# Mixer output projection split into three row groups with a re-interleaved step order, and single-operand column sums in the convolution layer norm

A Trainium2 kernel in Tile, reviewed for correctness before it was run.

## The reference

~~~python
import jax, jax.numpy as jnp
from jax import lax
import numpy as np
D_MODEL = 1024
BATCH = 1
SEQ = 512
DEPTH = 2
DEC_BATCH = 8
DEC_SEQ = 1
PAST_LEN = 1024
PAGE_SIZE = 128
RET_HEADS = 4
RET_DK = 64
RET_DV = 128
RET_CHUNK = 128
ATT_HEADS = 4
KV_HEADS = 2
HEAD_DIM = 64
WINDOW = 128
ATT_BLOCK = 128
CONV_CH = 256
CONV_K = 31
FFN_DIM = 2816
EPS = 1e-6
NEG_INF = -1e30
SPLITS = (RET_HEADS * RET_DK, RET_HEADS * RET_DK, RET_HEADS * RET_DV, RET_HEADS * RET_DV,
          ATT_HEADS * HEAD_DIM, KV_HEADS * HEAD_DIM, KV_HEADS * HEAD_DIM, 2 * CONV_CH)
IN_DIM = sum(SPLITS)
MIX_DIM = RET_HEADS * RET_DV + ATT_HEADS * HEAD_DIM + CONV_CH
kernel_name = 'hymba_style_retention_swa_conformer_step'
def rms_norm(x, g):
    xf = x.astype(jnp.float32)
    y = xf * lax.rsqrt(jnp.mean(xf * xf, axis=-1, keepdims=True) + EPS)
    return (y * g.astype(jnp.float32)).astype(x.dtype)
def layer_norm(x, g, b):
    xf = x.astype(jnp.float32)
    mu = jnp.mean(xf, axis=-1, keepdims=True)
    var = jnp.mean(jnp.square(xf - mu), axis=-1, keepdims=True)
    y = (xf - mu) * lax.rsqrt(var + EPS) * g.astype(jnp.float32) + b.astype(jnp.float32)
    return y.astype(x.dtype)
def swiglu_ffn(x, wg, wu, wd):
    return (jax.nn.silu(x @ wg) * (x @ wu)) @ wd
def retention_log_decay():
    return jnp.log1p(-jnp.exp2(-5.0 - jnp.arange(RET_HEADS, dtype=jnp.float32)))
def alibi_slopes():
    return jnp.exp2(-8.0 * (jnp.arange(ATT_HEADS, dtype=jnp.float32) + 1.0) / ATT_HEADS)
def retention(q, k, v, s0):
    B, L = q.shape[:2]
    c = RET_CHUNK if L % RET_CHUNK == 0 else L
    n = L // c
    lg = retention_log_decay()
    pos = jnp.arange(c, dtype=jnp.float32)
    diff = pos[:, None] - pos[None, :]
    inner_decay = jnp.where(diff >= 0, jnp.exp(lg[:, None, None] * jnp.maximum(diff, 0.0)), 0.0)
    q_decay = jnp.exp(lg[:, None] * (pos + 1.0))
    k_decay = jnp.exp(lg[:, None] * (c - 1.0 - pos))
    chunk_decay = jnp.exp(lg * c)
    def to_chunks(t):
        return t.astype(jnp.float32).reshape(B, n, c, RET_HEADS, t.shape[-1]).transpose(1, 0, 3, 2, 4)
    qc = to_chunks(q)
    kc = to_chunks(k * (RET_DK ** -0.5))
    vc = to_chunks(v)
    def step(s, inp):
        qi, ki, vi = inp
        a = jnp.einsum('bhid,bhjd->bhij', qi, ki) * inner_decay
        o = (jnp.einsum('bhij,bhjv->bhiv', a, vi)
             + jnp.einsum('bhid,bhdv->bhiv', qi, s) * q_decay[:, :, None])
        s = s * chunk_decay[:, None, None] + jnp.einsum('bhjd,bhjv->bhdv', ki * k_decay[:, :, None], vi)
        return s, o
    s_final, o = lax.scan(step, s0.astype(jnp.float32), (qc, kc, vc))
    o = o.transpose(1, 0, 3, 2, 4).reshape(B, L, RET_HEADS, RET_DV)
    return o, s_final
def swa_attention(q, k, v, k_buf, v_buf, sinks, base_pos):
    B, L = q.shape[:2]
    P = k_buf.shape[1]
    G = ATT_HEADS // KV_HEADS
    k_all = jnp.concatenate([k_buf.astype(k.dtype), k], axis=1)
    v_all = jnp.concatenate([v_buf.astype(v.dtype), v], axis=1)
    bq = ATT_BLOCK if L % ATT_BLOCK == 0 else L
    nb = L // bq
    kidx = jnp.arange(nb)[:, None] * bq + jnp.arange(bq + P)[None, :]
    kb = jnp.take(k_all, kidx, axis=1)
    vb = jnp.take(v_all, kidx, axis=1)
    qb = q.reshape(B, nb, bq, KV_HEADS, G, HEAD_DIM)
    s = jnp.einsum('bnqhgd,bnshd->bnhgqs', qb, kb).astype(jnp.float32)
    qpos = base_pos + jnp.arange(L).reshape(nb, bq)
    kpos = base_pos - P + kidx
    dist = qpos[:, :, None] - kpos[:, None, :]
    valid = (dist >= 0) & (dist < WINDOW) & (kpos[:, None, :] >= 0)
    slopes = alibi_slopes().reshape(KV_HEADS, G)
    bias = -slopes[None, :, :, None, None] * dist[:, None, None].astype(jnp.float32)
    s = jnp.where(valid[:, None, None], s + bias, NEG_INF)
    sink = jnp.broadcast_to(sinks.astype(jnp.float32).reshape(KV_HEADS, G)[None, None, :, :, None, None],
                            s.shape[:-1] + (1,))
    p = jax.nn.softmax(jnp.concatenate([s, sink], axis=-1), axis=-1)[..., :-1]
    o = jnp.einsum('bnhgqs,bnshd->bnqhgd', p.astype(v.dtype), vb).reshape(B, L, ATT_HEADS * HEAD_DIM)
    return o, k_all[:, -WINDOW:], v_all[:, -WINDOW:]
def conformer_conv(a, gate, buf, w, b, ln_g, ln_b, pw):
    u = a * jax.nn.sigmoid(gate)
    u_all = jnp.concatenate([buf.astype(u.dtype), u], axis=1)
    y = lax.conv_general_dilated(u_all, w[:, None, :].astype(u.dtype), (1,), 'VALID',
                                 dimension_numbers=('NWC', 'WIO', 'NWC'),
                                 feature_group_count=CONV_CH) + b
    y = jax.nn.silu(layer_norm(y, ln_g, ln_b))
    return y @ pw, u_all[:, -(CONV_K - 1):]
def layer(x, ret_s, k_buf, v_buf, conv_buf, base_pos, p):
    B, L, _ = x.shape
    x = x + 0.5 * swiglu_ffn(rms_norm(x, p['ffn1_norm']), p['ffn1_wg'], p['ffn1_wu'], p['ffn1_wd'])
    h = rms_norm(x, p['mix_norm'])
    z = h @ p['w_in']
    rq, rk, rv, rg, aq, ak, av, cu = jnp.split(z, np.cumsum(SPLITS)[:-1].tolist(), axis=-1)
    o_r, ret_new = retention(rq.reshape(B, L, RET_HEADS, RET_DK), rk.reshape(B, L, RET_HEADS, RET_DK),
                             rv.reshape(B, L, RET_HEADS, RET_DV), ret_s)
    o_r = rms_norm(o_r, p['ret_norm_g']).astype(x.dtype).reshape(B, L, RET_HEADS * RET_DV) * jax.nn.silu(rg)
    q = rms_norm(aq.reshape(B, L, ATT_HEADS, HEAD_DIM), p['q_norm_g']) * (HEAD_DIM ** -0.5)
    k = rms_norm(ak.reshape(B, L, KV_HEADS, HEAD_DIM), p['k_norm_g'])
    v = av.reshape(B, L, KV_HEADS, HEAD_DIM)
    o_a, k_new, v_new = swa_attention(q, k, v, k_buf, v_buf, p['sinks'], base_pos)
    ca, cg = jnp.split(cu, 2, axis=-1)
    o_c, conv_new = conformer_conv(ca, cg, conv_buf, p['conv_w'], p['conv_b'], p['conv_ln_g'],
                                   p['conv_ln_b'], p['conv_pw'])
    y = jnp.concatenate([o_r, o_a.astype(x.dtype), o_c.astype(x.dtype)], axis=-1) @ p['w_out']
    x = x + y
    x = x + 0.5 * swiglu_ffn(rms_norm(x, p['ffn2_norm']), p['ffn2_wg'], p['ffn2_wu'], p['ffn2_wd'])
    return x, ret_new, k_new, v_new, conv_new
def setup_inputs(seed: int = 0) -> dict:
    key = jax.random.key(seed)
    ks = iter(jax.random.split(key, 32))
    f32 = jnp.float32
    def nrm(shape, scale):
        return jax.random.normal(next(ks), shape, f32) * scale
    def gain(shape):
        return 1.0 + nrm(shape, 0.1)
    swa_buf = min(WINDOW, PAST_LEN)
    return {
        'x_prompt': nrm((BATCH, SEQ, D_MODEL), 1.0),
        'x_sample': nrm((DEC_BATCH, DEC_SEQ, D_MODEL), 1.0),
        'state_ret': nrm((DEPTH, DEC_BATCH, RET_HEADS, RET_DK, RET_DV), 0.5),
        'cache_k_win': nrm((DEPTH, DEC_BATCH, swa_buf, KV_HEADS, HEAD_DIM), 1.0),
        'cache_v_win': nrm((DEPTH, DEC_BATCH, swa_buf, KV_HEADS, HEAD_DIM), 1.0),
        'state_conv': nrm((DEPTH, DEC_BATCH, CONV_K - 1, CONV_CH), 0.5),
        'ffn1_norm': gain((DEPTH, D_MODEL)),
        'ffn1_wg': nrm((DEPTH, D_MODEL, FFN_DIM), D_MODEL ** -0.5),
        'ffn1_wu': nrm((DEPTH, D_MODEL, FFN_DIM), D_MODEL ** -0.5),
        'ffn1_wd': nrm((DEPTH, FFN_DIM, D_MODEL), FFN_DIM ** -0.5),
        'mix_norm': gain((DEPTH, D_MODEL)),
        'w_in': nrm((DEPTH, D_MODEL, IN_DIM), D_MODEL ** -0.5),
        'ret_norm_g': gain((DEPTH, RET_HEADS, RET_DV)),
        'q_norm_g': gain((DEPTH, HEAD_DIM)),
        'k_norm_g': gain((DEPTH, HEAD_DIM)),
        'sinks': nrm((DEPTH, ATT_HEADS), 0.5),
        'conv_w': nrm((DEPTH, CONV_K, CONV_CH), CONV_K ** -0.5),
        'conv_b': nrm((DEPTH, CONV_CH), 0.02),
        'conv_ln_g': gain((DEPTH, CONV_CH)),
        'conv_ln_b': nrm((DEPTH, CONV_CH), 0.02),
        'conv_pw': nrm((DEPTH, CONV_CH, CONV_CH), CONV_CH ** -0.5),
        'w_out': nrm((DEPTH, MIX_DIM, D_MODEL), MIX_DIM ** -0.5),
        'ffn2_norm': gain((DEPTH, D_MODEL)),
        'ffn2_wg': nrm((DEPTH, D_MODEL, FFN_DIM), D_MODEL ** -0.5),
        'ffn2_wu': nrm((DEPTH, D_MODEL, FFN_DIM), D_MODEL ** -0.5),
        'ffn2_wd': nrm((DEPTH, FFN_DIM, D_MODEL), FFN_DIM ** -0.5),
    }
def reference(x_prompt, x_sample, state_ret, cache_k_win, cache_v_win, state_conv,
              ffn1_norm, ffn1_wg, ffn1_wu, ffn1_wd, mix_norm, w_in, ret_norm_g, q_norm_g, k_norm_g,
              sinks, conv_w, conv_b, conv_ln_g, conv_ln_b, conv_pw, w_out,
              ffn2_norm, ffn2_wg, ffn2_wu, ffn2_wd):
    B = x_prompt.shape[0]
    dt = x_prompt.dtype
    hp, hs = x_prompt, x_sample
    ret_p, ret_s, kp, ks_, vp, vs, cp, cs = [], [], [], [], [], [], [], []
    for l in range(DEPTH):
        p = dict(ffn1_norm=ffn1_norm[l], ffn1_wg=ffn1_wg[l], ffn1_wu=ffn1_wu[l], ffn1_wd=ffn1_wd[l],
                 mix_norm=mix_norm[l], w_in=w_in[l], ret_norm_g=ret_norm_g[l], q_norm_g=q_norm_g[l],
                 k_norm_g=k_norm_g[l], sinks=sinks[l], conv_w=conv_w[l], conv_b=conv_b[l],
                 conv_ln_g=conv_ln_g[l], conv_ln_b=conv_ln_b[l], conv_pw=conv_pw[l], w_out=w_out[l],
                 ffn2_norm=ffn2_norm[l], ffn2_wg=ffn2_wg[l], ffn2_wu=ffn2_wu[l], ffn2_wd=ffn2_wd[l])
        hp, r1, k1, v1, c1 = layer(
            hp,
            jnp.zeros((B, RET_HEADS, RET_DK, RET_DV), jnp.float32),
            jnp.zeros((B, WINDOW, KV_HEADS, HEAD_DIM), dt),
            jnp.zeros((B, WINDOW, KV_HEADS, HEAD_DIM), dt),
            jnp.zeros((B, CONV_K - 1, CONV_CH), dt),
            0, p)
        hs, r2, k2, v2, c2 = layer(hs, state_ret[l], cache_k_win[l], cache_v_win[l], state_conv[l],
                                   PAST_LEN, p)
        ret_p.append(r1); ret_s.append(r2)
        kp.append(k1); ks_.append(k2)
        vp.append(v1); vs.append(v2)
        cp.append(c1); cs.append(c2)
    return (hp, hs, jnp.stack(ret_p), jnp.stack(ret_s), jnp.stack(kp), jnp.stack(ks_),
            jnp.stack(vp), jnp.stack(vs), jnp.stack(cp), jnp.stack(cs))
_drawn_inputs = setup_inputs
def setup_inputs(seed=0):
    import zlib
    import numpy as np
    out = dict(_drawn_inputs(seed))
    spreads = {}
    factors = {'q_norm_g': 3.873, 'sinks': 8.0, 'conv_b': 3.648, 'conv_ln_b': 7.222}
    for name, (base, spread) in spreads.items():
        noise = np.random.default_rng([zlib.crc32(name.encode()), seed]).standard_normal(out[name].shape)
        drawn = base * np.exp(spread * noise) if base else spread * noise
        out[name] = __import__('jax').numpy.asarray(drawn.astype(out[name].dtype))
    for name, factor in factors.items():
        out[name] = (out[name] * factor).astype(out[name].dtype)
    return out
~~~

## The kernel before

This version passed the check below.

Parts that the change does not touch are left out, as marked.

~~~python
import math
from contextlib import ExitStack
import numpy as np
import concourse.bass as bass
import concourse.tile as tile
from concourse import mybir
from concourse._compat import with_exitstack
F32 = mybir.dt.float32
F32R = mybir.dt.float32r
AF = mybir.ActivationFunctionType
ALU = mybir.AluOpType
AX = mybir.AxisListType
DEPTH, D, SEQ, NB = 2, 1024, 512, 8
KD = D // 128
NT = SEQ + NB
HN = NT // 2
FFN = 2816
NF = FFN // 128
PAIRED = (5, 6, 7, 9, 10, 11, 13, 14, 15, 17, 18, 20, 21)
GROUPS = ((0, 8, True), (8, 16, True), (16, 22, False))
JP = 4
CK = 31
EPS = 1e-6
UNIT = 2 * NT
CT = 8
PC = JP * 128
PRODUCTS = ("a11", "s1", "s2", "a12", "s3", "s4", "a22")
LNEXP, SILU = "natural_log_exp_and_others", "silu_and_others"
P_OFF, P_COLS = {}, 0
for _n, _w in (
    ("ffn1_norm", KD), ("mix_norm", KD), ("ffn2_norm", KD), ("ret_g", 4), ("q_g", 1), ("k_g", 1),
    ("sinks", 4), ("sink32", 1), ("conv_w", 2 * CK), ("conv_b", 2), ("ln_g", 2), ("ln_b", 2),
):
    P_OFF[_n] = P_COLS
    P_COLS += _w
C_OFF, C_COLS = {}, 0
for _n, _w in (
    ("ident", 128), ("kdec", 4), ("cd", 2), ("gs", 2), ("bias", 1024), ("decT", 512), ("qdec", 256), ("bias32", 128),
    ("blk64", 128),
):
    C_OFF[_n] = C_COLS
    C_COLS += _w
C_MIX = C_OFF["bias"]
def shape_constants():
    c = np.zeros((128, C_COLS), np.float64)
    def put(name, a):
        a = np.asarray(a, np.float64)
        a = a.reshape(a.shape[0], -1)
        c[: a.shape[0], C_OFF[name] : C_OFF[name] + a.shape[1]] = a
    h = np.arange(4)
    lg = np.log1p(-np.exp2(-5.0 - h))
    slope = np.exp2(-2.0 * (h + 1.0))
    p = np.arange(128)
    put("ident", np.eye(128))
    j, i = p[:, None, None], p[None, None, :]
    put("decT", np.where(i >= j, 0.125 * np.exp(-lg[None, [0, 2, 1, 3], None] * (j + 1)), 0.0))
    head = 2 * np.arange(2)[None, :] + (p // 64)[:, None]
    put("qdec", np.exp(lg[head][:, :, None] * (i + 1)))
    put("kdec", 0.125 * np.exp(lg[None, :] * (127 - p[:, None])))
    put("cd", np.exp(lg[head] * 128))
    put("gs", np.exp(lg[head]))
    dist = p[:, None, None] + 128 - np.arange(256)[None, None, :]
    put("bias", np.where((dist >= 0) & (dist < 128), -slope[None, :, None] * dist, -1e30))
    r = np.arange(32)
    put("bias32", -slope[r // 8][:, None] * ((128 - p) % 128)[None, :])
    put("blk64", ((p // 64)[:, None] == (p // 64)[None, :]) / 64.0)
    return c.astype(np.float32)
ORDER = """
CG0 al nrm h nrm pw l nrm pw h nrm l nrm CG0 rd RK0 CG0 CA0 h RK0 l CA1 CA0 h CG0 t l t t t CG1 t h t l t t t t CA1 t
RV1 h CG1 t CG1 l t t t t RV2 h t t RV1 l t t t t RV3 t RV1 h t RV2 l t t t t t RK1 h l t RV3 RV2 t ts ts RV1 RK1 t h
l RV2 RV1 RK1 RK1 RV2 RQ0 RK1 CG1 t t t t RQ0 t t h t l t t t t RQ1 RV3 RV0 h RQ1 qr l t t t t t RG0 t h t RV0 l t t t
RG0 t t RV0 AQ0 h t RG0 l t t t t AQ1 h AQ0 l t t RV0 h RV3 AQ1 RV3 RV0 t ri2 t AQ1 rv ri0 rv AQ1 RK0 cv ri0 AQ0 AQ0
rl AK0 AQ1 cv ri2 AQ1 rs0 cv RK0 rs0 AQ1 l h rs1 AV0 l rs1 AK0 AK0 RG1 h AK0 AV0 l AV0 rm RG1 h RG1 l AQ0 rm rm cv AQ0
RG2 AQ0 cv qs cv RG3 h RG2 cv l RG2 cv h RG3 AV0 RG3 cv AV0 RK0 kv cv kv cv kv AK0 l AK0 ri2 AK0 AK0 ri0 ri2 s1 ri0 n0
n2 s1 n1 n0 n3 s0 n3 n2 s0 n0 n1 n0 s3 s1 g0 n2 s1 n1 n2 g0 s1 n1 g2 n3 g1 s1 g1 g0 n3 g3 s0 s1 sa s2 g2 s3 g1 g3 s3
s1 s1 g2 g3 s0 s0 s1 sa a0 s3 s3 s2 a1 sa a0 s2 sa a2 a1 h s2 s2 l s3 a2 a3 s3 sa s3 a3 h sa s0 l s3 sa s0 s3 s0 sa s0
s2 a4 s0 s2 a5 a4 a6 a5 sa h s2 a6 a7 s2 s2 b0 l h l b1 b0 b0 b1 b0 b0 b2 h b0 b1 b1 b2 b1 b2 b1 b2 b3 l b4 h b3 b3 l
b2 b3 b5 b4 b3 b2 b4 b3 b4 b6 h b5 b5 l b4 b5 b7 a7 b6 b5 b4 b5 b6 b6 b7 b6 b7 b6 b7 b7 b7
""".split()
START = "x0 h0 x1 s0 s1 h1 x2 x3 s2 h2 x4 s3 x5 s4 h3 x6 s5 x7 s6 s7 c2".split()
OUT = dict(a=("R0", "R1", "R2", "R3"), b=("A0", "A1", "C0", "C1"))
def ffn_steps():
    steps = [("hidden", f) for f in range(NF)]
    for n, g in reversed(list(enumerate(GROUPS))):
        steps.insert(min(g[1] + 1, NF), ("down", n))
    return steps
def ffn_tiles(first, gate, up):
    return [(o, k) for k in range(KD) for o in (gate, up)] if first else [(o, k) for o in (gate, up) for k in range(KD)]
def streams():
    w_in = [n for i, n in enumerate(ORDER) if len(n) == 3 and n[:2].isupper() and n not in ORDER[:i]]
    w_out = [(r, int(n[1])) for i, n in enumerate(ORDER) if n[0] in OUT and n[1:].isdigit() and n not in ORDER[:i] for r in OUT[n[0]]]
    return w_in, w_out
MIX_CHUNKS = (len(streams()[0]) * KD + len(streams()[1])) // CT
RAW = 4
@with_exitstack
def step_kernel(ctx: ExitStack, tc: tile.TileContext, io: dict):
    nc = tc.nc
    def pool(name, bufs, **kw):
        return ctx.enter_context(tc.tile_pool(name=name, bufs=bufs, **kw))
    const = pool("const", 1)
    wraw = pool("wraw", RAW)
    wspl = pool("wspl", 3)
    units = pool("units", 22)
    work = pool("work", 6)
    small = pool("small", 1)
    psum = pool("psum", 4, space=bass.MemoryType.PSUM)
    dram = pool("dram", 2, space=bass.MemoryType.DRAM)
    x = const.tile([128, KD, NT], F32, name="x")
    xh = const.tile([128, KD, NT], F32R, name="xh")
    xl = const.tile([128, KD, NT], F32R, name="xl")
    acc = const.tile([128, NT], F32, name="acc")
    R = const.tile([128, NT], F32, name="R")
    Rd = const.tile([128, 2, NT], F32, name="Rd")
    par = const.tile([128, DEPTH, P_COLS], F32, name="par")
    cc = const.tile([128, C_MIX], F32, name="cc")
    mixc = []
    epst = const.tile([128, 1], F32, name="epst")
    ones = {}
    def cst(name, *shape):
        n = int(np.prod(shape))
        c = C_OFF[name]
        if c < C_MIX:
            a = cc[:, c : c + n]
        else:
            c -= C_MIX
            a = mixc[c // 1024][:, c % 1024 : c % 1024 + n]
        if len(shape) == 2:
            a = a.rearrange("p (a b) -> p a b", a=shape[0])
        return a
    def prm(l, name, i=0, n=1):
        o = P_OFF[name] + i
        return par[:, l, o : o + n]
    ident = cst("ident", 128)
    def v2(t):
        return t.rearrange("p (a b) -> p a b", a=2)
    def unit(dt=F32):
        return units.tile([128, UNIT], dt, tag="m", name="m")
    def load_mix_constants():
        mixc[:] = [unit() for _ in range(2)]
        for t, a in zip(mixc, io["cm"]):
            nc.gpsimd.dma_start(t[:, :1024], a)
    def wt(name, n=NT, dt=F32, bufs=None):
        return work.tile([128, n], dt, tag="t", name=name)
    def ptile():
        return psum.tile([128, 2, 512], F32, tag="o", name="o")
    NCH = io["w"].shape[0]
    seq, slot = [], [0]
    def add_chunks(n):
        for _ in range(n):
            seq.append(("chunk", chunk[0]))
            slot.append(slot[-1] + 2)
# ... lines 152 to 176 left out
    def load(dma=True):
        while loaded[0] < NCH and (loaded[0] < RAW or loaded[0] - RAW in done):
            i = loaded[0]
            loaded[0] += 1
            raw[i] = wraw.tile([128, CT * 128], F32, tag="w", name="w")
            if dma:
                nc.sync.dma_start(raw[i], io["w"][i])
    def sums(u):
# ... lines 185 to 191 left out
        (a21, a11), (a22, a12) = ((raw[j][:, :PC], raw[j][:, PC:]) for j in (i, i + 1))
        if name == "s1":
            nc.vector.tensor_add(Rd[:, 0, :PC], a21, a22)
        elif name == "s2":
            nc.vector.tensor_sub(a21, a21, a11)
            nc.vector.tensor_add(Rd[:, 1, :PC], a21, a22)
        elif name == "s4":
            nc.vector.tensor_sub(Rd[:, 0, :PC], a12, Rd[:, 1, :PC])
    def source(u):
# ... lines 201 to 203 left out
        if name[0] == "a":
            return dict(a11=raw[i][:, PC:], a12=raw[i + 1][:, PC:], a22=raw[i + 1][:, :PC])[name]
        return raw[i][:, :PC] if name == "s3" else Rd[:, int(name == "s2"), :PC]
    def parts_of(u):
        tag = ("wh", "wl")
        if seq[u][0] == "chunk":
            return tuple(wspl.tile([128, CT * 128], F32R, tag=t, name=t) for t in tag)
        t = tag[slot[u] % 2]
        w = wspl.tile([128, CT * 128], F32R, tag=t, name=t)
# ... lines 213 to 222 left out
    def split_lo(n=9):
        for u in pending[:n]:
            h, lo = spl[u]
            nc.vector.tensor_sub(lo, source(u), h.bitcast(F32))
            name, i = seq[u]
            if name in ("chunk", "s3", "a22"):
                done.add(i + (name == "a22"))
                load()
# ... lines 231 to 274 left out
    def split(h, lo, src):
        nc.scalar.copy(h, src)
        nc.vector.tensor_sub(lo, src, h.bitcast(F32))
    def colsum(o, w, parts):
        for i, v in enumerate(parts):
            for s in range(2):
# ... lines 281 to 287 left out
    def rsqrt(out, o):
        m = o[:, :, :HN]
        y0, t = wt("y0"), wt("nt")
        table(LNEXP)
        nc.scalar.activation(v2(y0), m, AF.Ln, bias=epst)
# ... lines 293 to 297 left out
    def prep(l, gain, k):
# ... lines 299 to 304 left out
        yield
        s = acc if k == 0 else wt("sq")
        nc.scalar.activation(s, x[:, k], AF.Square)
        yield
# ... lines 309 to 311 left out
    def norm():
        ah, al = wt("ah", dt=F32R), wt("al", dt=F32R)
        nc.scalar.copy(ah, acc)
        yield
        nc.vector.tensor_sub(al, acc, ah.bitcast(F32))
        yield
        o = ptile()
        colsum(o, ones[1024], (ah, al))
        yield
        yield from rsqrt(R, o)
# ... lines 322 to 339 left out
    def hidden(norm, first):
# ... lines 341 to 345 left out
        if first:
            run(norm)
        t, u = wt("t"), wt("u")
        nc.vector.tensor_mul(v2(t), og[:, :, :HN], v2(R))
        nc.vector.tensor_mul(v2(u), ou[:, :, :HN], v2(R))
# ... lines 351 to 358 left out
    MEET = dict(a11=(0, 0), a12=(0, 1), s4=(0, 2), s2=(1, 0), s1=(1, 1), a22=(1, 2), s3=(1, 3))
    def meet(b, t):
        return {n: (b, t)[i][c] for n, (i, c) in MEET.items()}
    def halves(h, lo):
        return [tuple(z[:, i * HN : (i + 1) * HN] for z in (h, lo)) for i in range(4)]
# ... lines 364 to 373 left out
    def input_sums(l, name, j, xs):
# ... lines 375 to 377 left out
        xs.append(meet(b, halves(th, tl)))
        xg = wt("xg"), wt("xg")
        for t, k in zip(xg, (e, o)):
            nc.scalar.activation(t, x[:, k], AF.Copy, scale=prm(l, name, k))
# ... lines 382 to 404 left out
    def seven(blocks, late, last, early=None):
# ... lines 406 to 409 left out
        advance()
        product("s1", m5, blocks, True)
        if early:
            early(m5)
        advance()
        product("s2", c22, blocks, False)
        nc.scalar.copy(c12, c22)
        advance()
        product("a12", c11, blocks, False)
        advance()
        product("s3", c22, blocks, False)
        nc.scalar.copy(c21, c22)
        advance()
# ... lines 423 to 437 left out
    def pair_hidden(blocks):
        t, u, v = wt("t"), wt("u"), wt("v")[:, :HN]
        def late(c12, c22, m5):
            for d, c in ((t, c12), (u, c22)):
# ... lines 442 to 482 left out
    def mix(l, after):
        ret, att, conv = {}, {}, {}
        rk = small.tile([128, 20], F32, tag="rt", name="rt")
        rt, kdr = rk[:, :4], rk[:, 4:].rearrange("p (c h) -> p c h", c=4)
        su = small.tile([128, 80], F32, tag="su", name="su")
        vs, ks = su[:, :32].rearrange("p (h b) -> p h b", h=4), su[:, 32:48].rearrange("p (a b) -> p a b", a=2)
        qs = su[:, 48:80].rearrange("p (a b e) -> p a b e", a=2, e=2)
        nc.gpsimd.memset(qs, 0.0)
        pw = (const.tile([128, 512], F32R, tag="pwh", name="pwh"), const.tile([128, 512], F32R, tag="pwl", name="pwl"))
        pwr = wt("pwr")[:, :512]
        nc.sync.dma_start(pwr, io["pw"][l])
        def two(t):
# ... lines 495 to 507 left out
        def pw_split():
            if l == 0:
                nc.vector.tensor_copy(ones[64], cst("blk64", 128))
            nc.scalar.copy(pw[0], pwr)
            yield
# ... lines 513 to 516 left out
                nc.vector.tensor_mul(
                    Rd[:, a, :SEQ].rearrange("p (c t) -> p c t", c=4), R[:, :SEQ].rearrange("p (c t) -> p c t", c=4),
                    cst("qdec", 2, 128)[:, a].unsqueeze(1).to_broadcast([128, 4, 128]),
                )
                nc.vector.tensor_copy(Rd[:, a, SEQ:], R[:, SEQ:])
            yield
        def token_scales():
            o = ptile()
            for c in range(4):
                nc.tensor.transpose(
                    o[:, 0, 32 * c : 32 * c + 32], R[:32, c * 128 : (c + 1) * 128], ident[:32, :32]
                )
            yield
            nc.vector.tensor_copy(rt, o[:, 0, :128].rearrange("p (c r) -> p c r", c=4)[:, :, 0])
            nc.vector.tensor_mul(
                kdr, rt.unsqueeze(2).to_broadcast([128, 4, 4]), cst("kdec", 4).unsqueeze(1).to_broadcast([128, 4, 4])
            )
            yield
        def conv_a(c):
            o = in_tile()
            yield
            if c == 0:
                conv["y"] = two(unit())
            u = unit()
            ub = u[:, : 30 + SEQ]
            flat = u[:, 30 + SEQ : 30 + SEQ + NB * CK]
            us = flat.rearrange("p (b t) -> p b t", b=NB)
            nc.gpsimd.memset(ub[:, :30], 0.0)
            nc.sync.dma_start(flat, io["s_conv"][l, c])
            a = wt("ca")
            nc.vector.scalar_tensor_tensor(v2(a), o[:, :, :HN], 0.5, v2(R), op0=ALU.mult, op1=ALU.mult)
            conv[c] = a, ub, us, flat
            yield
        def conv_g(c):
            o = in_tile()
            yield
            g = wt("cg")
            nc.vector.tensor_mul(v2(g), o[:, :, :HN], v2(R))
            yield
            table(SILU)
            nc.scalar.activation(g, g, AF.Tanh, scale=0.5)
            yield
            a, ub, us, flat = conv[c]
            nc.vector.scalar_tensor_tensor(ub[:, 30:], g[:, :SEQ], 1.0, a[:, :SEQ], op0=ALU.add, op1=ALU.mult)
            nc.vector.scalar_tensor_tensor(us[:, :, 30], g[:, SEQ:], 1.0, a[:, SEQ:], op0=ALU.add, op1=ALU.mult)
            nc.gpsimd.dma_start(io["o_convp"][l, c], ub[:, SEQ:])
            nc.gpsimd.dma_start(io["o_convs"][l, c], flat)
            yield
        def conv_taps():
            for c in range(2):
                y = conv["y"][:, c]
                ub, us = conv[c][1:3]
                bias = prm(l, "conv_b", c)
                for j in range(CK):
                    w = prm(l, "conv_w", c * CK + j)
                    if j == 0:
                        nc.vector.tensor_scalar(y[:, :SEQ], ub[:, :SEQ], w, bias, op0=ALU.mult, op1=ALU.add)
                    else:
                        nc.vector.scalar_tensor_tensor(
                            y[:, :SEQ], ub[:, j : j + SEQ], w, y[:, :SEQ], op0=ALU.mult, op1=ALU.add
                        )
                    yield
                t = wt("cs")[:, : NB * CK].rearrange("p (b t) -> p b t", b=NB)
                w = prm(l, "conv_w", c * CK, CK).unsqueeze(1).to_broadcast([128, NB, CK])
                nc.vector.tensor_mul(t, us, w)
                nc.vector.reduce_sum(y[:, SEQ:], t, axis=AX.X)
                nc.vector.tensor_scalar(y[:, SEQ:], y[:, SEQ:], bias, None, op0=ALU.add)
                yield
        def conv_rest():
            y = conv["y"]
            o = ptile()
            colsum(o, ones[256], [y[:, 0], y[:, 1]])
            yield
            yc = two(unit())
            for c in range(2):
                nc.vector.tensor_sub(v2(yc[:, c]), v2(y[:, c]), o[:, :, :HN])
            yield
            nc.scalar.activation(y, yc, AF.Square)
            yield
            o = ptile()
            colsum(o, ones[256], [y[:, 0], y[:, 1]])
            yield
            r = wt("lnr")
            yield from rsqrt(r, o)
            for c in range(2):
                nc.vector.tensor_mul(y[:, c], yc[:, c], r)
            yield
            hi, lo = two(unit(F32R)), two(unit(F32R))
            table(SILU)
            for c in range(2):
                nc.scalar.activation(
                    y[:, c], y[:, c], AF.Silu, scale=prm(l, "ln_g", c), bias=prm(l, "ln_b", c)
                )
                nc.scalar.copy(hi[:, c], y[:, c])
            yield
            for c in range(2):
                nc.vector.tensor_sub(lo[:, c], y[:, c], hi[:, c].bitcast(F32))
            yield
            os = []
            for m in range(2):
                o = ptile()
                os.append(o)
                for k in range(2):
                    s = slice(k * 256 + m * 128, k * 256 + m * 128 + 128)
                    mm3(o, (pw[0][:, s], pw[1][:, s]), hi[:, k], lo[:, k], k == 0, k == 1)
            yield
            hl = two(unit(F32R)), two(unit(F32R))
            for m, o in enumerate(os):
                nc.scalar.copy(v2(hl[0][:, m]), o[:, :, :HN])
            yield
            for m, o in enumerate(os):
                nc.vector.tensor_sub(v2(hl[1][:, m]), o[:, :, :HN], v2(hl[0][:, m]).bitcast(F32))
            conv["o"] = hl
            yield
        def att_load():
            for n in "kv":
                att[n + "flat"] = t = unit()[:, :1024]
                att[n + "new"] = t.rearrange("p (b j) -> p b j", b=NB)
                nc.sync.dma_start(t, io["c_" + n][l])
            m = att["m"] = unit()
            att["vtk"] = m[:, :512].rearrange("p (c d) -> p c d", c=4)
            nc.gpsimd.memset(m[:, 512:768], 0.0)
            yield
        def att_qk(g):
            o = in_tile()
            yield
            a = wt("az")
            nc.vector.tensor_mul(v2(a), o[:, :, :HN], v2(R))
            yield
            s, hl = wt("asq"), two(unit(F32R))
            nc.scalar.activation(s, a, AF.Square)
            nc.scalar.copy(hl[:, 0], s)
            yield
            nc.vector.tensor_sub(hl[:, 1], s, hl[:, 0].bitcast(F32))
            yield
            o = ptile()
            colsum(o, ones[64], (hl[:, 0], hl[:, 1]))
            yield
            r = wt("ar")
            yield from rsqrt(r, o)
            if g is not None:
                q = get(att, "q", lambda: two(unit()))[:, g]
                nc.vector.scalar_tensor_tensor(q, a, qg8[:, l : l + 1], r, op0=ALU.mult, op1=ALU.mult)
                yield
                return
            kT = att["k"] = unit()[:, :NT]
            nc.vector.scalar_tensor_tensor(kT, a, prm(l, "k_g"), r, op0=ALU.mult, op1=ALU.mult)
            yield
            nc.scalar.copy(att["knew"][:, :, 0], kT[:, SEQ:])
            nc.gpsimd.dma_start(io["o_kp"][l], kT[:, SEQ - 128 : SEQ])
            nc.gpsimd.dma_start(io["o_ks"][l], att["kflat"])
            yield
        def att_v():
# ... lines 670 to 685 left out
            vs = small.tile([NB, 128], F32, tag="vs", name="vs")
# ... lines 687 to 696 left out
        def att_prompt(n):
            nh = 1 if n == 0 else 2
            nk, c0 = 128 * nh, max(n - 1, 0)
            st = small.tile([128, 16], F32, tag=f"st{n % 2}", name="st")
            ng, den, es = (st[:, 4 * i : 4 * i + 4] for i in range(3))
            o = ptile()
            sc = o.rearrange("p a (b s) -> p (a b) s", b=2)
            for h in range(4):
                v, g = h // 2, h % 2
                s = slice(64 * v, 64 * v + 64)
                nc.tensor.matmul(
                    sc[:, h, :nk], lhsT=att["q"][s, g, n * 128 : (n + 1) * 128],
                    rhs=att["k"][s, c0 * 128 : c0 * 128 + nk], start=True, stop=True,
                )
            yield
            P = unit()[:, : 4 * nk].rearrange("p (h s) -> p h s", h=4)
# ... lines 713 to 737 left out
            PT = unit()
# ... lines 739 to 741 left out
            for g in range(2):
                for v in range(2):
                    for s in range(nh):
                        i = (2 * v + g) * nh + s
                        nc.tensor.matmul(
                            o[64 * v : 64 * v + 64, 0, g * 128 : (g + 1) * 128],
                            lhsT=att["vtk"][:, c0 + s, 64 * v : 64 * v + 64], rhs=PT[:, i * 128 : (i + 1) * 128],
                            start=s == 0, stop=s == nh - 1,
                        )
# ... lines 751 to 764 left out
        def att_sample():
            st = small.tile([32, 4], F32, tag="st32", name="st32")
            ng, den, es = (st[:, i : i + 1] for i in range(3))
            p32 = small.tile([32, 128], F32, tag="p32", name="p32")
# ... lines 769 to 826 left out
        def ret_v(h):
            o = in_tile()
            yield
            vT = wt("vT")
            nc.scalar.copy(v2(vT), o[:, :, :HN])
            yield
# ... lines 833 to 845 left out
        def ret_vs():
# ... lines 847 to 849 left out
            vst = small.tile([32, 128], F32, tag="p32", name="vst")
            nc.scalar.copy(vst, o[:32, 0, :128])
            sc = ret["sc"] = dram.tile([32, 128], F32, tag="sc", name="sc")
            nc.gpsimd.dma_start(sc, vst)
            yield
        def ret_load():
            ret["sflat"] = [unit()[:, :1024] for _ in range(2)]
            ret["s0"] = [t.rearrange("p (b v) -> p b v", b=NB) for t in ret["sflat"]]
            ret["vb"] = [unit()[:, :1024].rearrange("p (b v) -> p b v", b=NB) for _ in range(2)]
            for a in range(2):
# ... lines 860 to 866 left out
        def ret_state(a):
            s0, vb = ret["s0"][a], ret["vb"][a]
            kb = ks[:, a].unsqueeze(2).to_broadcast([128, NB, 128])
            nc.vector.scalar_tensor_tensor(vb, vb, 0.125, kb, op0=ALU.mult, op1=ALU.mult)
            yield
            nc.vector.scalar_tensor_tensor(s0, s0, cst("gs", 2)[:, a : a + 1], vb, op0=ALU.mult, op1=ALU.add)
            nc.gpsimd.dma_start(io["o_rets"][l, a], ret["sflat"][a])
            yield
        def ret_kv():
            kv = [ptile() for _ in range(2)]
            for c in range(4):
                for h in range(4):
                    a, e = divmod(h, 2)
                    nc.tensor.matmul(
                        kv[c // 2][64 * e : 64 * e + 64, c % 2, a * 128 : (a + 1) * 128],
                        lhsT=ret["ktk"][:, c, 64 * h : 64 * h + 64], rhs=ret["vtk"][c // 2][:, c % 2, h],
                        start=True, stop=True,
                    )
            yield
            S = ret["S"] = unit()[:, :1024].rearrange("p (c a v) -> p c a v", c=4, a=2)
            nc.scalar.copy(S[:, 0], kv[0][:, 0, :256].rearrange("p (a v) -> p a v", a=2))
            yield
            for c in range(1, 4):
                for a in range(2):
                    nc.vector.scalar_tensor_tensor(
                        S[:, c, a], S[:, c - 1, a], cst("cd", 2)[:, a : a + 1],
                        kv[c // 2][:, c % 2, a * 128 : (a + 1) * 128], op0=ALU.mult, op1=ALU.add,
                    )
            for e in range(2):
# ... lines 896 to 905 left out
        def ret_sample_q():
            for e in range(2):
                s = slice(64 * e, 64 * e + 64)
                nc.scalar.copy(qs[s, :, :, e], ret["q"][s, :, SEQ:])
            yield
        def ret_prompt(c0):
            o = ptile()
            sc = o.rearrange("p e (i a t) -> p e i a t", i=2, a=2)
            for i in range(2):
                t = slice((c0 + i) * 128, (c0 + i + 1) * 128)
                for h in range(4):
                    a, e = divmod(h, 2)
# ... lines 918 to 923 left out
            for i in range(2):
                nc.vector.scalar_tensor_tensor(
                    au[:, i], sc[:, :, i], rt[:, c0 + i : c0 + i + 1],
                    cst("decT", 512).rearrange("p (e a t) -> p e a t", e=2, a=2), op0=ALU.mult, op1=ALU.mult,
                )
# ... lines 929 to 931 left out
            for i in range(2):
                c = c0 + i
                for a in range(2):
                    for e in range(2):
# ... lines 936 to 939 left out
            for i in range(2):
                c = c0 + i
                t = slice(c * 128, (c + 1) * 128)
                for a in range(2):
# ... lines 944 to 951 left out
            for a in range(2):
                t = ret_o(a)[:, :, c0 * 128 : (c0 + 2) * 128]
                nc.scalar.copy(t.rearrange("p e (i t) -> p e i t", i=2), oo[:, :, :, a])
            yield
        def ret_o(a):
            return get(ret, ("oT", a), lambda: two(unit()))
        def ret_sample():
            o = ptile()
            for a in range(2):
                for b in range(NB):
                    i = a * 16 + 2 * b
                    nc.tensor.matmul(
                        o[:, 0, i : i + 2], lhsT=ret["s0"][a][:, b], rhs=qs[:, a, b], start=True, stop=True
                    )
                yield
            for a in range(2):
                nc.scalar.copy(
                    ret_o(a)[:, :, SEQ:], o[:, 0, 16 * a : 16 * a + 16].rearrange("p (b e) -> p e b", e=2)
                )
            yield
        def ret_norm(h):
            oT = ret_o(h // 2)[:, h % 2]
            s = wt("rsq")
            nc.scalar.activation(s, oT, AF.Square)
            yield
            o = ptile()
            colsum(o, ones[128], [s])
            yield
            r = wt("rr")
            yield from rsqrt(r, o)
            nc.vector.scalar_tensor_tensor(oT, oT, prm(l, "ret_g", h), r, op0=ALU.mult, op1=ALU.mult)
            yield
        def ret_gate(h):
            o = in_tile()
            yield
            sg = get(ret, ("g", h // 2), lambda: two(unit()))[:, h % 2]
            nc.vector.tensor_mul(v2(sg), o[:, :, :HN], v2(R))
            yield
            table(SILU)
            nc.scalar.activation(sg, sg, AF.Silu)
            yield
        def ret_out(h):
            sg, oT = ret["g", h // 2][:, h % 2], ret_o(h // 2)[:, h % 2]
            nc.vector.tensor_mul(sg, sg, oT)
            yield
            hi, lo = ret["hl", h] = xh[:, h], xl[:, h]
            nc.scalar.copy(hi, sg)
            yield
            nc.vector.tensor_sub(lo, sg, hi.bitcast(F32))
            yield
        def row_input(name):
            j = int(name[1])
            if name[0] == "R":
                return ret["hl", j]
            h_, l_ = (att if name[0] == "A" else conv)["o"]
            return h_[:, j], l_[:, j]
        def out(names, m, last):
            o = ptile()
            for i, n in enumerate(names):
                mm3(o, next_tile(False), *row_input(n), i == 0, i == len(names) - 1)
            yield
            nc.vector.tensor_add(v2(x[:, m]), v2(x[:, m]), o[:, :, :HN])
            yield
            if last:
                yield from after(m)
        def chunk_hi():
            while True:
                split_hi()
                yield
        def chunk_lo():
            while True:
                split_lo(1)
                yield
        steps = dict(
            h=chunk_hi(), l=chunk_lo(), nrm=norm(), pw=pw_split(), rd=decayed(), ts=token_scales(), t=conv_taps(),
            cv=conv_rest(), al=att_load(), AK0=att_qk(None), AV0=att_v(), qs=att_sample_q(), qr=ret_sample_q(), sa=att_sample(),
            rv=ret_vs(), rl=ret_load(), kv=ret_kv(), rm=ret_sample(), ri0=ret_prompt(0), ri2=ret_prompt(2),
        )
        for i in range(KD):
            steps.update({n + str(i): out(rows, i, n == max(OUT)) for n, rows in OUT.items()})
        for i in range(4):
            steps.update({
                f"RV{i}": ret_v(i), f"RG{i}": ret_gate(i), f"n{i}": ret_norm(i), f"g{i}": ret_out(i),
                f"s{i}": att_prompt(i),
            })
        for i in range(2):
            steps.update({
                f"CA{i}": conv_a(i), f"CG{i}": conv_g(i), f"AQ{i}": att_qk(i), f"RK{i}": ret_k(i),
                f"RQ{i}": ret_q(i), f"rs{i}": ret_state(i),
            })
        for name in ORDER:
            next(steps[name])
    ctx.enter_context(tc.manual_schedule())
    nc.vector.memset(epst, EPS)
    nc.scalar.dma_start(par, io["par"])
    load(False)
    spl[0], spl[1] = parts_of(0), parts_of(1)
    nxt[0] = 2
    done.update((0, 1))
    def load_x(a, b):
        nc.sync.dma_start(x[:, a:b], io["x"][a:b].rearrange("k p t -> p k t"))
    def half(f, i):
        s = slice(i % 2 * 512, i % 2 * 512 + 512)
        f(i // 2, s)
    def half_load(i, s):
        nc.sync.dma_start(raw[i][:, s], io["w"][i][:, s])
    def half_split(i, s):
        split(spl[i][0][:, s], spl[i][1][:, s], raw[i][:, s])
    load_x(0, 1)
    half(half_load, 0)
    load_x(1, 2)
    half(half_load, 1)
    load_x(2, 4)
    half(half_load, 2)
    load_x(4, 6)
    half(half_load, 3)
    load_x(6, 8)
    nc.sync.dma_start(raw[2], io["w"][2])
    nc.sync.dma_start(cc, io["cc"])
    nc.sync.dma_start(raw[3], io["w"][3])
    onef = wt("onef")[:, :128]
    nc.vector.memset(onef, 1.0 / 1024)
    ones[1024] = const.tile([128, 128], F32R, tag="one1024", name="one1024")
    nc.vector.tensor_copy(ones[1024], onef)
    ones[64] = const.tile([128, 128], F32R, tag="one64", name="one64")
    for n in (256, 128):
        ones[n] = const.tile([128, 128], F32, tag=f"one{n}", name=f"one{n}")
        nc.vector.memset(ones[n], 1.0 / n)
    nsink = const.tile([128, DEPTH, 5], F32, name="nsink")
    nc.vector.tensor_scalar(nsink, par[:, :, P_OFF["sinks"] : P_OFF["sinks"] + 5], -1.0, None, op0=ALU.mult)
    qg8 = const.tile([128, DEPTH], F32, name="qg8")
    for l in range(DEPTH):
        nc.vector.tensor_scalar(qg8[:, l : l + 1], prm(l, "q_g"), 0.125, None, op0=ALU.mult)
    table(LNEXP)
    parts = [prep(0, "ffn1_norm", k) for k in range(KD)]
    for step in START:
        if step[0] == "h":
            half(half_split, int(step[1]))
        elif step[0] == "c":
            split_hi()
            split_lo()
        elif step[0] == "x":
            next(parts[int(step[1])])
            next(parts[int(step[1])])
        else:
            run(parts[int(step[1])])
    first_norm = norm()
    next(first_norm)
    next(first_norm)
    def store(m):
# ... lines 1102 to 1110 left out
def host_arrays(i):
    f = {n: np.asarray(a) for n, a in i.items()}
    c = np.ascontiguousarray
    a = {}
# ... lines 1115 to 1143 left out
    w = f["w_in"]
    rq, rk, rv, rg, aq, ak, av, ca, cg = np.split(w, [256, 512, 1024, 1536, 1792, 1920, 2048, 2304], axis=2)
    aq = aq.reshape(DEPTH, D, 2, 2, 64).transpose(0, 1, 3, 2, 4).reshape(DEPTH, D, 256)
    by = dict(RQ=rq, RK=rk, RV=rv, RG=rg, AQ=aq, AK=ak, AV=av, CA=ca, CG=cg)
    w = np.concatenate([by[n[:2]][:, :, int(n[2]) * 128 : int(n[2]) * 128 + 128] for n in w_in], axis=2)
    w_in = cols(w).reshape(DEPTH, -1, 128, 1024)
    w = f["w_out"]
    att = w[:, 512:768].reshape(DEPTH, 2, 2, 64, D).transpose(0, 2, 1, 3, 4).reshape(DEPTH, 256, D)
    row = {f"R{h}": w[:, h * 128 : h * 128 + 128] for h in range(4)}
    row.update({f"A{g}": att[:, g * 128 : g * 128 + 128] for g in range(2)})
    row.update({f"C{g}": w[:, 768 + g * 128 : 896 + g * 128] for g in range(2)})
    w_out = np.stack([row[r].reshape(DEPTH, 128, KD, 128)[:, :, m] for r, m in w_out], axis=1)
    w_out = w_out.reshape(DEPTH, -1, CT, 128, 128).transpose(0, 1, 3, 2, 4).reshape(DEPTH, -1, 128, 1024)
    a["w"] = np.concatenate([ffn[0], w_in, w_out, ffn[1]], axis=1).reshape(-1, 128, 1024)
    a["pw"] = c(f["conv_pw"].reshape(DEPTH, 2, 128, 256).transpose(0, 2, 1, 3)).reshape(DEPTH, 128, 512)
    def feat(v):
        return v.reshape(DEPTH, -1, 128).transpose(2, 0, 1)
    def rows(v, n):
        return np.broadcast_to(v[None], (128, DEPTH, n))
    sink32 = np.tile(np.repeat(f["sinks"], 8, axis=1), (1, 4)).T[:, :, None]
    par = dict(
        ffn1_norm=feat(f["ffn1_norm"]), mix_norm=feat(f["mix_norm"]), ffn2_norm=feat(f["ffn2_norm"]),
        ret_g=f["ret_norm_g"].transpose(2, 0, 1),
        q_g=np.tile(f["q_norm_g"], (1, 2)).T[:, :, None], k_g=np.tile(f["k_norm_g"], (1, 2)).T[:, :, None],
        sinks=rows(f["sinks"], 4), sink32=sink32,
        conv_w=f["conv_w"].reshape(DEPTH, CK, 2, 128).transpose(3, 0, 2, 1).reshape(128, DEPTH, 2 * CK),
        conv_b=feat(f["conv_b"]), ln_g=feat(f["conv_ln_g"]), ln_b=feat(f["conv_ln_b"]),
# ... lines 1171 to 1178 left out
    a["c_v"] = f["cache_v_win"].reshape(DEPTH, NB, 128, 128).transpose(0, 2, 1, 3).reshape(DEPTH, 128, 1024)
    return {n: c(v) for n, v in a.items()}
OUTS = dict(
    y=(KD, 128, NT), o_retp=(DEPTH, 4, 64, 128), o_rets=(DEPTH, 2, 128, 1024), o_kp=(DEPTH, 128, 128),
# ... lines 1183 to 1185 left out
def kernel(**inputs):
# ... lines 1187 to 1191 left out
    for n, a in arrays.items():
        io[n] = nc.dram_tensor(f"in_{n}", a.shape, mybir.dt.from_np(a.dtype), kind="ExternalInput").ap()
    for n, s in OUTS.items():
        io[n] = nc.dram_tensor(f"out_{n}", s, F32, kind="ExternalOutput").ap()
    with tile.TileContext(nc) as tc:
        step_kernel(tc, io)
    r = _run(nc, [{f"in_{n}": a for n, a in arrays.items()}], core_ids=[0])
    o = {n: np.asarray(r.results[0][f"out_{n}"]) for n in OUTS}
    y = o["y"].reshape(D, NT).T
# ... lines 1201 to 1217 left out
~~~

## The change

The convolution rows of the output projection become their own group, `c=("C0", "C1")`. They can then run as soon as the convolution branch is finished and fill TensorE while the retention norms and attention softmax occupy the other engines. Weight tiles are packed on the host from the same `ORDER`, and the weight-split steps `h` and `l` are re-placed so that each follows the chunk it replaces. The layer norm first adds its two channel halves on VectorE, so each column sum needs one matmul pass instead of two.

~~~diff
--- before.py
+++ after.py
@@ -66,20 +66,21 @@
     put("blk64", ((p // 64)[:, None] == (p // 64)[None, :]) / 64.0)
     return c.astype(np.float32)
 ORDER = """
 CG0 al nrm h nrm pw l nrm pw h nrm l nrm CG0 rd RK0 CG0 CA0 h RK0 l CA1 CA0 h CG0 t l t t t CG1 t h t l t t t t CA1 t
-RV1 h CG1 t CG1 l t t t t RV2 h t t RV1 l t t t t RV3 t RV1 h t RV2 l t t t t t RK1 h l t RV3 RV2 t ts ts RV1 RK1 t h
-l RV2 RV1 RK1 RK1 RV2 RQ0 RK1 CG1 t t t t RQ0 t t h t l t t t t RQ1 RV3 RV0 h RQ1 qr l t t t t t RG0 t h t RV0 l t t t
-RG0 t t RV0 AQ0 h t RG0 l t t t t AQ1 h AQ0 l t t RV0 h RV3 AQ1 RV3 RV0 t ri2 t AQ1 rv ri0 rv AQ1 RK0 cv ri0 AQ0 AQ0
-rl AK0 AQ1 cv ri2 AQ1 rs0 cv RK0 rs0 AQ1 l h rs1 AV0 l rs1 AK0 AK0 RG1 h AK0 AV0 l AV0 rm RG1 h RG1 l AQ0 rm rm cv AQ0
-RG2 AQ0 cv qs cv RG3 h RG2 cv l RG2 cv h RG3 AV0 RG3 cv AV0 RK0 kv cv kv cv kv AK0 l AK0 ri2 AK0 AK0 ri0 ri2 s1 ri0 n0
-n2 s1 n1 n0 n3 s0 n3 n2 s0 n0 n1 n0 s3 s1 g0 n2 s1 n1 n2 g0 s1 n1 g2 n3 g1 s1 g1 g0 n3 g3 s0 s1 sa s2 g2 s3 g1 g3 s3
-s1 s1 g2 g3 s0 s0 s1 sa a0 s3 s3 s2 a1 sa a0 s2 sa a2 a1 h s2 s2 l s3 a2 a3 s3 sa s3 a3 h sa s0 l s3 sa s0 s3 s0 sa s0
-s2 a4 s0 s2 a5 a4 a6 a5 sa h s2 a6 a7 s2 s2 b0 l h l b1 b0 b0 b1 b0 b0 b2 h b0 b1 b1 b2 b1 b2 b1 b2 b3 l b4 h b3 b3 l
-b2 b3 b5 b4 b3 b2 b4 b3 b4 b6 h b5 b5 l b4 b5 b7 a7 b6 b5 b4 b5 b6 b6 b7 b6 b7 b6 b7 b7 b7
+RV1 h CG1 t CG1 l t t t t RV2 h t t RV1 l t t t t RV3 t RV1 h t RV2 l t t t t t RK1 h l t RV3 RV2 t ts ts RV1 RK1 t h l
+RV2 RV1 RK1 RK1 RV2 RQ0 RK1 CG1 t t t t RQ0 t t h t l t t t t RQ1 RV3 RV0 h RQ1 qr l t t t t t RG0 t h t RV0 l t t t
+RG0 t t RV0 AQ0 h t RG0 l t t t t AQ1 h AQ0 l t t RV0 h RV3 AQ1 RV3 RV0 t ri2 t AQ1 rv ri0 rv AQ1 RK0 cv ri0 AQ0 AQ0 rl
+AK0 AQ1 cv ri2 AQ1 rs0 cv RK0 rs0 AQ1 l h rs1 AV0 l rs1 AK0 AK0 RG1 h AK0 AV0 l AV0 rm RG1 h RG1 l AQ0 rm rm cv AQ0 RG2
+AQ0 cv qs cv RG3 h RG2 cv l RG2 cv h RG3 AV0 RG3 cv AV0 RK0 kv cv kv cv kv AK0 l AK0 ri2 AK0 AK0 ri0 ri2 s1 c0 ri0 n0
+n2 s1 n1 n0 c0 n3 s0 n3 n2 s0 n0 n1 n0 s3 c1 c2 c1 c3 h c2 c4 c3 l c4 s1 g0 n2 s1 n1 n2 g0 s1 n1 g2 n3 g1 s1 g1 g0 n3
+g3 s0 s1 sa c5 c6 c5 c7 h c6 c7 s2 l g2 s3 g1 g3 s3 s1 s1 g2 g3 s0 s0 s1 sa a0 s3 s3 s2 a1 h sa a0 s2 l sa a2 a1 s2 s2
+s3 a2 a3 h s3 sa s3 l a3 sa s0 s3 sa s0 s3 s0 sa s0 s2 a4 s0 s2 a5 h a4 a6 a5 l sa s2 a6 a7 h s2 s2 b0 l b1 b0 b0 b1 b0
+b0 b2 b0 b1 b1 b2 b1 b2 b1 b2 b3 h b4 b3 b3 l b2 b3 b5 b4 b3 b2 b4 b3 b4 b6 b5 b5 b4 b5 b7 h a7 b6 b5 l b4 b5 b6 b6 b7
+b6 b7 b6 b7 b7 b7
 """.split()
 START = "x0 h0 x1 s0 s1 h1 x2 x3 s2 h2 x4 s3 x5 s4 h3 x6 s5 x7 s6 s7 c2".split()
-OUT = dict(a=("R0", "R1", "R2", "R3"), b=("A0", "A1", "C0", "C1"))
+OUT = dict(a=("R0", "R1", "R2", "R3"), b=("A0", "A1"), c=("C0", "C1"))
 def ffn_steps():
     steps = [("hidden", f) for f in range(NF)]
     for n, g in reversed(list(enumerate(GROUPS))):
         steps.insert(min(g[1] + 1, NF), ("down", n))
@@ -583,19 +584,23 @@
                 nc.vector.tensor_scalar(y[:, SEQ:], y[:, SEQ:], bias, None, op0=ALU.add)
                 yield
         def conv_rest():
             y = conv["y"]
-            o = ptile()
-            colsum(o, ones[256], [y[:, 0], y[:, 1]])
+            ys = wt("ys")
+            nc.vector.tensor_add(ys, y[:, 0], y[:, 1])
+            o = ptile()
+            colsum(o, ones[256], [ys])
             yield
             yc = two(unit())
             for c in range(2):
                 nc.vector.tensor_sub(v2(yc[:, c]), v2(y[:, c]), o[:, :, :HN])
             yield
             nc.scalar.activation(y, yc, AF.Square)
-            yield
-            o = ptile()
-            colsum(o, ones[256], [y[:, 0], y[:, 1]])
+            ys = wt("ys")
+            nc.vector.tensor_add(ys, y[:, 0], y[:, 1])
+            yield
+            o = ptile()
+            colsum(o, ones[256], [ys])
             yield
             r = wt("lnr")
             yield from rsqrt(r, o)
             for c in range(2):
@@ -1027,9 +1032,9 @@
             cv=conv_rest(), al=att_load(), AK0=att_qk(None), AV0=att_v(), qs=att_sample_q(), qr=ret_sample_q(), sa=att_sample(),
             rv=ret_vs(), rl=ret_load(), kv=ret_kv(), rm=ret_sample(), ri0=ret_prompt(0), ri2=ret_prompt(2),
         )
         for i in range(KD):
-            steps.update({n + str(i): out(rows, i, n == max(OUT)) for n, rows in OUT.items()})
+            steps.update({n + str(i): out(rows, i, n == "b") for n, rows in OUT.items()})
         for i in range(4):
             steps.update({
                 f"RV{i}": ret_v(i), f"RG{i}": ret_gate(i), f"n{i}": ret_norm(i), f"g{i}": ret_out(i),
                 f"s{i}": att_prompt(i),
~~~

## The check

The check is the build for the chip, then a run in the instruction-level simulator with its race detector on. The run must end, and the outputs must be finite and agree with the reference within bounds. The ways it can end:

A. it passes
B. a data race: two accesses to the same memory (SBUF, PSUM or DRAM) that nothing orders, a PSUM bank conflict among them
C. a semaphore race: a wait that different increments can meet, or an increment or clear that is not ordered with a wait and can change what the wait sees
D. deadlock or hang: instructions wait on each other for ever, whether the build finds the cycle, the simulator stops, or the run times out
E. NaN or inf turns up in an output or on the way
F. wrong values: finite, but they differ from the reference by more than the check allows
G. a read of memory that was never written or still holds another tile's data, or an access out of bounds
H. the build refuses the kernel: no space, an operand or instruction that the hardware rules do not allow, or a check of the builder such as low-precision accumulation
I. the chip stops the program with an error

## The review, before the run

**Step counts.** With `c`, `h` and `l` removed, the new `ORDER` equals the old one token for token. Each of `c0`..`c7` appears twice, which matches the two segments of `out` when `last` is false. `n == "b"` keeps `after(m)` on the group that runs last. Safe.

**Weight stream.** `streams()` packs tiles in first-appearance order on both host and device. All `w_in` names come before `c0`. The total is still 160 + 64 tiles, or 28 chunks. Safe.

**Split lookahead.** The old order has 28 `h` and 28 `l`; the new one has 29 of each. Call the chunks already split at entry P. The old order then forces P to be 1 or 2. Every new `h` comes after a chunk's last consumer (`c3 h`, `c7 h`, `a1 h`, …, `b7 h`), so the lead peaks at P+1, at most 3, which `wspl` holds. The next FFN starts one chunk further ahead, and the first FFN already starts with three split. Probably safe.

**conv["o"].** `cv` occurs 11 times. `conv_rest` has 11 segments if `rsqrt` yields once, and the four tokens per `n` and seven per `AQ` confirm that it does. The operands are therefore ready before `c0`. Safe.

**Layer-norm sums.** Adding the halves in fp32 before one `colsum` gives the same value. `ret_norm` already passes a one-element list. The second `ys` holds a `work` slot from the third `cv` to the fourth. At AQ1's last segment the live tiles are two `az`, `y0`, `nt`, `ar` and `ys`. That is six of six, and hidden code could add another. Doubtful.

**PSUM slots.** `ptile()` is [128, 2, 512] fp32, two banks, and the pool has four slots. The Trainium skill's PSUM page gives 8 banks per partition, so there is no spare. Live tiles around the new block, traced from the end of the retention work:

- `s1` takes its score tile while `ri0` still holds `oo`. `c0` makes three, which is fine. `ri0` then frees `oo`, and `s1`'s second segment presumably frees its scores.
- `n0` (2nd token) runs `colsum` into a tile, and `c0` is freed.
- `s0`, `n3` (2nd), `n2` (2nd): four live, namely n0, s0 scores, n3, n2.
- `s0` (2nd) frees its scores, and `n1` (2nd) brings the count back to four.
- `n0` (4th) frees one, and `s3` takes it for its scores: n1, n2, n3 and s3 are live.

The old order keeps to exactly four here. It next runs `s1 g0 n2 …`, which drains `n2` and `n1` before another PSUM tile is allocated.

The new order inserts `c1 c2 c1 c3 h c2 c4 c3 l c4` at that point. `c1` executes `o = ptile()` as a fifth tile and `c2` as a sixth. The third tokens of `n1`, `n2` and `n3`, which start `yield from rsqrt(r, o)` and read those sums, all come after the block. `s3`'s second token comes after `c7`.

The order is fixed by `tc.manual_schedule()`. The first matmul of `c1` needs a slot that only later instructions can release. On VectorE, `c1`'s `nc.vector.tensor_add(v2(x[:, m]), …)` stands before the last segment of `n2`, whose Newton step appears to read the PSUM sum again. PE waits for VectorE, and VectorE waits for PE. No slot can be freed, and the build should report the cycle.

The same accounting gives exactly four at `kv` plus the two `os` tiles of `cv`, and never five anywhere checked in the old order. That supports the model.

**Races and numerics.** The framework tracks dependencies on `x`, `xh` and the PSUM tiles. The changed addition order into `x` is harmless.

**Least trust:** the `s3 c1 c2 c1 c3` run in `ORDER`.

A 0.07, B 0.01, C 0.01, D 0.86, E 0.005, F 0.015, G 0.01, H 0.015, I 0.005

Forecast: D.

## The result

The version deadlocked.

~~~text
DeadlockException: Deadlock detected!
Tile w_6269 (needed by I-6270, InstDMACopy from kernel.py::184) is waiting for a slot of tag 'w' (without tag= or offset=, a tile's tag is its name) of pool 'wraw' (bufs=4); all of that tag's slots are held by w_5819, w_5838, w_5995, w_6087.
Tile wh_6250 (needed by I-6252, InstTensorCopy from kernel.py::222) is waiting for a slot of tag 'wh' (without tag= or offset=, a tile's tag is its name) of pool 'wspl' (bufs=3); all of that tag's slots are held by wh_5832, wh_5982, wh_6000.
Tile o_6210 (needed by I-6211, InstMatmult from kernel.py::267) is waiting for a slot of tag 'o' (without tag= or offset=, a tile's tag is its name) of pool 'psum' (bufs=4); all of that tag's slots are held by o_6180, o_6183, o_6198, o_6205.
If the tiles on a line above must be live at the same time, raise bufs= for their tag or give some of them another tag.
  line 1201, in kernel: with tile.TileContext(nc) as tc:
~~~

## The repair

A later version passed the same check. Against the failing version:

~~~diff
--- before.py
+++ after.py
@@ -65,24 +65,24 @@
     put("bias32", -slope[r // 8][:, None] * ((128 - p) % 128)[None, :])
     put("blk64", ((p // 64)[:, None] == (p // 64)[None, :]) / 64.0)
     return c.astype(np.float32)
 ORDER = """
 CG0 al nrm h nrm pw l nrm pw h nrm l nrm CG0 rd RK0 CG0 CA0 h RK0 l CA1 CA0 h CG0 t l t t t CG1 t h t l t t t t CA1 t
 RV1 h CG1 t CG1 l t t t t RV2 h t t RV1 l t t t t RV3 t RV1 h t RV2 l t t t t t RK1 h l t RV3 RV2 t ts ts RV1 RK1 t h l
 RV2 RV1 RK1 RK1 RV2 RQ0 RK1 CG1 t t t t RQ0 t t h t l t t t t RQ1 RV3 RV0 h RQ1 qr l t t t t t RG0 t h t RV0 l t t t
 RG0 t t RV0 AQ0 h t RG0 l t t t t AQ1 h AQ0 l t t RV0 h RV3 AQ1 RV3 RV0 t ri2 t AQ1 rv ri0 rv AQ1 RK0 cv ri0 AQ0 AQ0 rl
 AK0 AQ1 cv ri2 AQ1 rs0 cv RK0 rs0 AQ1 l h rs1 AV0 l rs1 AK0 AK0 RG1 h AK0 AV0 l AV0 rm RG1 h RG1 l AQ0 rm rm cv AQ0 RG2
-AQ0 cv qs cv RG3 h RG2 cv l RG2 cv h RG3 AV0 RG3 cv AV0 RK0 kv cv kv cv kv AK0 l AK0 ri2 AK0 AK0 ri0 ri2 s1 c0 ri0 n0
-n2 s1 n1 n0 c0 n3 s0 n3 n2 s0 n0 n1 n0 s3 c1 c2 c1 c3 h c2 c4 c3 l c4 s1 g0 n2 s1 n1 n2 g0 s1 n1 g2 n3 g1 s1 g1 g0 n3
-g3 s0 s1 sa c5 c6 c5 c7 h c6 c7 s2 l g2 s3 g1 g3 s3 s1 s1 g2 g3 s0 s0 s1 sa a0 s3 s3 s2 a1 h sa a0 s2 l sa a2 a1 s2 s2
+AQ0 cv qs cv RG3 h RG2 cv l RG2 cv h RG3 AV0 RG3 cv AV0 RK0 kv cv kv cv kv AK0 l AK0 ri2 AK0 AK0 ri0 ri2 s1 c0 c0 ri0
+n0 n2 s1 n1 n0 n3 s0 n3 n2 s0 n0 n1 n0 s3 s1 g0 n2 s1 n1 n2 g0 c1 c1 s1 n1 c2 c2 g2 c3 c3 n3 h c4 c4 g1 l s1 g1 g0 n3
+g3 s0 s1 sa c5 c5 c6 c6 c7 c7 h s2 l g2 s3 g1 g3 s3 s1 s1 g2 g3 s0 s0 s1 sa a0 s3 s3 s2 a1 h sa a0 s2 l sa a2 a1 s2 s2
 s3 a2 a3 h s3 sa s3 l a3 sa s0 s3 sa s0 s3 s0 sa s0 s2 a4 s0 s2 a5 h a4 a6 a5 l sa s2 a6 a7 h s2 s2 b0 l b1 b0 b0 b1 b0
-b0 b2 b0 b1 b1 b2 b1 b2 b1 b2 b3 h b4 b3 b3 l b2 b3 b5 b4 b3 b2 b4 b3 b4 b6 b5 b5 b4 b5 b7 h a7 b6 b5 l b4 b5 b6 b6 b7
-b6 b7 b6 b7 b7 b7
+b0 b2 b0 b1 b1 b2 b1 b2 b1 b2 b3 h b4 b3 b3 l b2 b3 b5 b4 b3 b2 b4 b3 b4 b6 b5 b5 b4 b5 b7 a7 b6 b5 b4 b5 b6 b6 b7 b6
+b7 b6 b7 b7 b7
 """.split()
 START = "x0 h0 x1 s0 s1 h1 x2 x3 s2 h2 x4 s3 x5 s4 h3 x6 s5 x7 s6 s7 c2".split()
 OUT = dict(a=("R0", "R1", "R2", "R3"), b=("A0", "A1"), c=("C0", "C1"))
 def ffn_steps():
     steps = [("hidden", f) for f in range(NF)]
     for n, g in reversed(list(enumerate(GROUPS))):
         steps.insert(min(g[1] + 1, NF), ("down", n))
     return steps
 def ffn_tiles(first, gate, up):
~~~

## Why

**The order of events.** `tc.manual_schedule()` keeps the order in which the steps are written. The failing stretch of `ORDER` reads `n3 s0 n3 n2 s0 n0 n1 n0 s3 c1 c2 c1 c3 h c2 c4 c3 l c4 s1 g0 n2 s1 n1 n2`.

`ret_norm` allocates its PSUM tile in its second token and starts `yield from rsqrt(r, o)` in its third. `att_prompt` allocates in its first token.

Before `c1`, second tokens have run for `n3`, `n2` and `n1`, and the first token for `s3`. The third tokens of all three norms and the second token of `s3` come after the `c1`..`c4` block. So four tiles are live, and `ptile()` has four slots. `c1`'s `o = ptile()` is the fifth.

**The tile numbers fit.**

- o_6180 is `n3`: a column sum of one part takes two matmuls, so the next number is 6183.
- o_6183 is `n2`.
- o_6198 is `n1`.
- o_6205 is `s3`: four score matmuls, 6206 to 6209, follow it.
- o_6210 is `c1`, the waiter.

**The other two lines follow from it.** If each `mm3` issues six matmuls (its body is left out), `c1` uses 6211 to 6222. `c2` is then tile 6223 with matmuls to 6235, `c1`'s add is 6236, and `c3` is tile 6237 with matmuls to 6249.

The `h` after `c3` then gets wh_6250, and its copy is I-6252, as printed. It waits for a weight chunk that `c3`'s matmuls have yet to read.

Counting on through `c2`, `c4`, `c3` and `l` gives w_6269 and I-6270, also as printed. That load needs a raw slot freed by a split that stands behind the blocked `h`. Neither pool closes a cycle of its own.

**The cycle.** The holders stand first in code order, then the waiter `c1`, then the steps that would release the holders. TensorE waits at `c1` for a slot. The release lies behind work that waits for `c1` or for matmuls after it: `c1`'s `tensor_add` on VectorE, the `h` copy, or both.

Which engine closes the loop is not settled, because the rest of `rsqrt`, the second segment of `att_prompt` and the body of `split_hi` are left out.

**The repair.** It moves `c1`..`c4` behind `n2 s1 n1 n2`, so in the written order `n2` has finished and given up its tile before `c1` asks. It also writes each pair back to back, `c1 c1 … c2 c2 … c3 c3`, so in the written order each output tile is added into `x` before the next is allocated, and at most one `c` tile is live.

This is a cure: the order now fits four slots, and `bufs` and the checker are untouched. Raising `bufs` was not open, since four tiles of two banks fill all eight banks.

By the count, pairing alone at the old place would still need a fifth slot (not run). The new place with the old interleaving would need two free slots at once (not run).

**What is not part of it.** `c0 c0` shortens one lifetime, but `c0` is not among the holders. Pairing `c5`..`c7` concerns a stretch after the point of the stall, and whether that stretch would have stalled is not shown.

The dropped `h` before `a7` and `l` after `b5` return the counts to 28 each. They stand far behind the stall, and whether the extra pair did harm is not shown either. The repair keeps the `ys` sums and the split of `OUT`, so they are not at fault.

## On a chip

The build stops on the cycle, so no program reached a chip. Were the same order and waits run there, TensorE would wait for a release that lies behind its own unissued matmuls, and the kernel would hang. This rests on the code and on the Trainium skill's page on debugging hangs, which names unsatisfiable waits as a usual cause.

## The review in hindsight

The review forecast the right letter and the right place. The step that decided it was the live-tile count up to `s3`, "n1, n2, n3 and s3 are live", followed by the check that the tokens which read those sums come after the inserted block. The four holders and the waiter in the message match that count.

Its account of how the loop closes was weaker. It said the Newton step of `rsqrt` "appears to read the PSUM sum again", which rests on lines left out above. The blocked `h` copy, which the message names, is another possible link, and the review did not trace it: wh_6250 waits on a chunk held until `c3`'s matmuls.

The doubt about the sixth `work` slot for `ys` came to nothing. The message names no tile of tag `t`, and the repaired version keeps `ys` and passes.

## What to carry to other kernels

When steps are moved in a hand-written schedule, list the live tiles of each tag at the insertion point, with the step that allocates each and the step that last reads it. If the pool is full there and every releasing step comes later, one more allocation deadlocks when each release also waits, through data or through an engine's in-order queue, for the step that allocates or for work behind it, however early that step's operands are ready. Trace those waits engine by engine. For PSUM, count banks too: a tile of two banks with four slots uses all eight, so `bufs` cannot be raised. When the tool lists several starved pools, count instruction numbers to find the earliest waiter, since the others may only queue behind it.
